# A change to a kernel

A Trainium2 kernel in raw Bass. Each change is traced through the code before it is run; then its result is given, and at the end why.

## The inputs

From the reference program:

~~~python
D_MODEL = 1024
BATCH = 1
SEQ = 512
DEPTH = 1
HEAD_DIM = 64
FOX_HEADS = 6
NSA_HEADS = 4
MOBA_HEADS = 6
FOX_W = FOX_HEADS * HEAD_DIM
NSA_W = NSA_HEADS * HEAD_DIM
MOBA_W = MOBA_HEADS * HEAD_DIM
N_BRANCHES = 3
Q_BLOCK = 128
NSA_Q_BLOCK = 64
MOBA_Q_BLOCK = 32
NSA_CMP_LEN = 32
NSA_CMP_STRIDE = 16
NSA_CMP_HIDDEN = 256
NSA_SEL_LEN = 64
NSA_TOPN = 16
NSA_LOCAL = 2
NSA_WINDOW = 512
MOBA_BLOCK = 256
MOBA_TOPK = 3
N_GROUPS = 4
EXPERTS_PER_GROUP = 4
N_EXPERTS = N_GROUPS * EXPERTS_PER_GROUP
TOPK_IN_GROUP = 2
EXPERT_HIDDEN = 256
RMS_EPS = 1e-6
NEG_INF = -1e30
FORCE_SCORE = 1e9
FORGET_BIAS_SHIFT = 3.0
IN_SPLITS = (FOX_W, FOX_W, FOX_W, FOX_HEADS,
             NSA_W, HEAD_DIM, HEAD_DIM, HEAD_DIM, HEAD_DIM, HEAD_DIM, HEAD_DIM, N_BRANCHES * NSA_HEADS,
             MOBA_W, MOBA_W, MOBA_W,
             N_BRANCHES * D_MODEL)
IN_COLS = sum(IN_SPLITS)
FORGET_COL = 3 * FOX_W
kernel_name = 'hybrid_fox_nsa_moba_hmoe'
_drawn_inputs = setup_inputs
def setup_inputs(seed: int = 0) -> dict:
    key = jax.random.key(seed)
    ks = jax.random.split(key, 21)
    f32 = jnp.float32
    L = DEPTH
    def nrm(k, shape, scale):
        return jax.random.normal(k, shape, f32) * scale
    b_in = nrm(ks[5], (L, IN_COLS), 0.02)
    b_in = b_in.at[:, FORGET_COL:FORGET_COL + FOX_HEADS].add(FORGET_BIAS_SHIFT)
    return {
        'x': nrm(ks[0], (BATCH, SEQ, D_MODEL), 1.0),
        'norm_mix_g': 1.0 + nrm(ks[1], (L, D_MODEL), 0.02),
        'norm_ffn_g': 1.0 + nrm(ks[2], (L, D_MODEL), 0.02),
        'final_norm_g': 1.0 + nrm(ks[3], (D_MODEL,), 0.02),
        'w_in': nrm(ks[4], (L, D_MODEL, IN_COLS), D_MODEL ** -0.5),
        'b_in': b_in,
        'cmp_w1': nrm(ks[6], (L, 2, NSA_CMP_LEN, HEAD_DIM, NSA_CMP_HIDDEN), (NSA_CMP_LEN * HEAD_DIM) ** -0.5),
        'cmp_b1': nrm(ks[7], (L, 2, NSA_CMP_HIDDEN), 0.02),
        'cmp_w2': nrm(ks[8], (L, 2, NSA_CMP_HIDDEN, HEAD_DIM), NSA_CMP_HIDDEN ** -0.5),
        'cmp_pos': nrm(ks[9], (L, 2, NSA_CMP_LEN, HEAD_DIM), 0.02),
        'w_br_fox': nrm(ks[10], (L, FOX_W, D_MODEL), FOX_W ** -0.5),
        'w_br_nsa': nrm(ks[11], (L, NSA_W, D_MODEL), NSA_W ** -0.5),
        'w_br_moba': nrm(ks[12], (L, MOBA_W, D_MODEL), MOBA_W ** -0.5),
        'w_out': nrm(ks[13], (L, D_MODEL, D_MODEL), D_MODEL ** -0.5),
        'w_route_grp': nrm(ks[14], (L, D_MODEL, N_GROUPS), D_MODEL ** -0.5),
        'b_route_grp': nrm(ks[15], (L, N_GROUPS), 0.01),
        'w_route_exp': nrm(ks[16], (L, D_MODEL, N_EXPERTS), D_MODEL ** -0.5),
        'b_route_exp': nrm(ks[17], (L, N_EXPERTS), 0.01),
        'w_exp_gate': nrm(ks[18], (L, N_EXPERTS, D_MODEL, EXPERT_HIDDEN), D_MODEL ** -0.5),
        'w_exp_up': nrm(ks[19], (L, N_EXPERTS, D_MODEL, EXPERT_HIDDEN), D_MODEL ** -0.5),
        'w_exp_down': nrm(ks[20], (L, N_EXPERTS, EXPERT_HIDDEN, D_MODEL), EXPERT_HIDDEN ** -0.5),
    }
def setup_inputs(seed=0):
    import zlib
    import numpy as np
    out = dict(_drawn_inputs(seed))
    spreads = {}
    factors = {'norm_mix_g': 2.755,
     'final_norm_g': 9.002,
     'cmp_b1': 19.604,
     'cmp_pos': 19.351,
     'b_route_grp': 59.992,
     'b_route_exp': 25.616,
     'norm_ffn_g': 5.366}
    for name, (base, spread) in spreads.items():
        noise = np.random.default_rng([zlib.crc32(name.encode()), seed]).standard_normal(out[name].shape)
        drawn = base * np.exp(spread * noise) if base else spread * noise
        out[name] = jnp.asarray(drawn.astype(out[name].dtype))
    for name, factor in factors.items():
        out[name] = (out[name] * factor).astype(out[name].dtype)
    return out
~~~

## The kernel

This version passes the check below. Parts that the changes do not touch are left out, as marked.

~~~python
from contextlib import ExitStack
import concourse.bass as bass
from concourse import mybir
F32 = mybir.dt.float32
F32R = mybir.dt.float32r
BF16 = mybir.dt.bfloat16
I32 = mybir.dt.int32
ALU = mybir.AluOpType
ACT = mybir.ActivationFunctionType
AX_X = mybir.AxisListType.X
P = 128
S = 512
D = 1024
KC = D // P
NB = S // P
HD = 64
FOX_H, NSA_H, MOBA_H = 6, 4, 6
# ... lines 18 to 23 left out
CMP_LEN, CMP_STRIDE, CMP_HID = 32, 16, 256
NCMP = (S - CMP_LEN) // CMP_STRIDE + 1
MOBA_BLOCK = 256
NE, NG, EPG = 16, 4, 4
EH = 256
# ... lines 29 to 33 left out
QSCALE = -(HD ** -0.5)
# ... lines 35 to 38 left out
MRAW, MSPLIT = 12, 4
NPROB, NPROBT, NSUM = 3, 3, 6
# ... lines 41 to 44 left out
R_ALL = R_FFN + KC
R_GATE = 24
def weight_stream():
    loads, pieces = [], []
# ... lines 49 to 52 left out
        for half, (kind, j, runs) in enumerate(pair):
            pieces.append(dict(load=len(loads) - 1, half=half, kind=kind, j=j, k=KC, n=sum(w for _, w in runs)))
    tiles = [tile(k, j, 384 * n + P * j) for n, k in enumerate(("fq", "fk", "fv")) for j in range(3)]
    tiles += [("sm", 0, [(C_FORGET, FOX_H), (C_GATE, 3 * NSA_H)])]
    tiles += [tile("nq", j, C_NSA + P * j) for j in range(2)]
    tiles += [tile(k, 0, C_NSA + 256 + P * n) for n, k in enumerate(("cc", "ss", "sw"))]
    tiles += [tile(k, j, C_MOBA + 384 * n + P * j) for n, k in enumerate(("mq", "mk", "mv")) for j in range(3)]
# ... lines 60 to 73 left out
def column_runs(runs):
    out, at = [], 0
# ... lines 76 to 86 left out
def mixer_order(pieces, units):
    seq, split, tiles = [("COLS", 0)], 0, 0
# ... lines 89 to 100 left out
        kind = pieces[p]["kind"]
# ... lines 102 to 112 left out
        if kind in ("fv", "mv", "ss", "sw"):
            after_tile.append(("VT", p))
# ... lines 115 to 124 left out
        kind, h, i = units[u]
# ... lines 126 to 145 left out
    sm = [pc["kind"] for pc in pieces].index("sm")
# ... lines 147 to 177 left out
def build(nc, x, norm_mix_g, norm_ffn_g, final_norm_g, w_in, b_in, cmp_w1, cmp_b1, cmp_w2, cmp_pos,
          w_br_fox, w_br_nsa, w_br_moba, w_out, w_route_grp, b_route_grp, w_route_exp, b_route_exp,
          w_exp_gate, w_exp_up, w_exp_down, out):
    loads, pieces = weight_stream()
# ... lines 182 to 184 left out
    proj_use, tp_use, o_use, sc_use = {}, {}, {}, {}
    for it in seq:
        kind, a = it
# ... lines 188 to 190 left out
        if kind in ("COLS", "XT", "VT", "SM", "TR", "OT", "CX", "CT"):
            tp_use[it] = len(tp_use)
        if kind in ("PV", "KS", "CH0", "CH1", "CK"):
            o_use[it] = len(o_use)
        if kind == "CO":
            for i in range(NB):
                o_use[("CO", i)] = len(o_use)
# ... lines 198 to 204 stand in the diff
        return "act" if it[0] in ("CT", "COLS") else "dve"
    def o_who(it):
        return "act" if it[0] in ("CH0", "CH1") else "dve"
    def emptied(uses, who):
        n, at = {"act": 0, "dve": 0}, {}
# ... lines 210 to 217 left out
    v_tiles = [it[1] for it in seq if it[0] == "VT"]
# ... lines 219 to 226 left out
        elif it[0] in ("CH0", "CH1"):
# ... lines 228 to 241 left out
    with ExitStack() as ctx:
        def sem(name):
            return ctx.enter_context(nc.semaphore(name))
        def sb(where, name, shape, dt=F32):
            return where.enter_context(nc.sbuf_tensor(name, shape, dt))
# ... lines 247 to 257 left out
        gcol = sb(ctx, "gcol", [P, KC])
        mix = ExitStack()
        hT_hi = sb(mix, "hT_hi", [P, KC, S], F32R)
        hT_lo = sb(mix, "hT_lo", [P, KC, S], F32R)
        w_hi = sb(mix, "w_hi", [P, NSPLIT, 1024], F32R)
        w_lo = sb(mix, "w_lo", [P, NSPLIT, 1024], F32R)
# ... lines 264 to 271 stand in the diff
        master = sb(mix, "master", [P, 2, S])
        foxmask = master[:, 1, :]
        prob = sb(mix, "prob", [P, NPROB, S])
        probT = sb(mix, "probT", [P, NPROBT, S])
        oT_hi = sb(mix, "oT_hi", [P, 5, S], F32R)
        oT_lo = sb(mix, "oT_lo", [P, 5, S], F32R)
        obuf = sb(mix, "obuf", [P, 2, NB, P])
        onsa = sb(mix, "onsa", [P, NB, 2 * P])
        shared = sb(mix, "shared", [P, 4, S])
        vstage = sb(mix, "vstage", [P, 2, S])
        rows = sb(mix, "rows", [P, P])
        cols = sb(mix, "cols", [P, R_ALL])
        halfb = sb(mix, "halfb", [P, 3 * KC])
        sel_head = sb(mix, "sel_head", [P, FOX_H, P], BF16)
# ... lines 286 to 299 stand in the diff
        stat = sb(mix, "stat", [P, 5, NB])
# ... lines 301 to 303 left out
        coef = sb(mix, "coef", [P, 2])
# ... lines 305 to 310 stand in the diff
        ffn = ExitStack()
        m_hi = sb(ffn, "m_hi", [P, MSPLIT, 1024], F32R)
        m_lo = sb(ffn, "m_lo", [P, MSPLIT, 1024], F32R)
        assert 2 * MSPLIT * 1024 == 2 * KC * S and 2 * NSPLIT * 1024 == NRAW * 2048
# ... lines 315 to 360 left out
        xT = h2T[:, :, :].rearrange("p a (b t) -> p (a b) t", t=S)
        mraw = [t[:, n, :] for t in (raw, raw_a, raw_b, raw_c) for n in range(NRAW)]
        x_in = [sem(f"x_in{i}") for i in range(NB)]
        w_landed = [sem(f"w_landed{i}") for i in range(NRAW)]
        (rows_zero, rows_in, small_in, filled, zeroed, const_ready, master_ready, cw_used, hi_done, lo_done,
# ... lines 366 to 377 stand in the diff
         fconst, e_hi, e_lo, e_used, e_tp, e_tp_hi, e_tp_free, sil_done, hid_done, y_done, acc_done,
         nsq_done, nvar_ready, nstd_done, last_root, fgain_pool, fin_act, fin_dve, out_done) = [sem(n) for n in (
# ... lines 380 to 383 left out
             "nsq_done nvar_ready nstd_done last_root fgain_pool fin_act fin_dve out_done").split()]
        (v_in, v_id, v_gath, v_tp, v_xT, v_gu, v_sil, v_hid, v_htp, v_hT, v_y, v_ev, v_out) = [sem(n) for n in (
            "v_in v_id v_gath v_tp v_xT v_gu v_sil v_hid v_htp v_hT v_y v_ev v_out").split()]
        e_landed = [sem(f"e_landed{i}") for i in range(MRAW)]
        xg_in = [sem(f"xg_in{i}") for i in range(2)]
        y_out = [sem(f"y_out{i}") for i in range(2)]
        back_in = [sem(f"back_in{i}") for i in range(NB)]
# ... lines 391 to 408 left out
        def wait_emptied(eng, counts, key, act_sem, dve_sem):
# ... lines 410 to 420 left out
        def wait_proj_emptied(eng, kind, j, d=0):
            wait_emptied(eng, proj_free, (piece_of[(kind, j)], d), proj_act, proj_dve)
# ... lines 423 to 469 left out
        block = ctx.enter_context(nc.Block())
# ... lines 471 to 476 stand in the diff
                sp.dma_start(w_rt[:, :, NG:NG + NE], w_route_exp[0].rearrange("(k p) n -> p k n", p=P),
# ... lines 478 to 492 left out
            sp.dma_start(rows[9:10, 0:FOX_H], b_in[0:1, C_FORGET:C_NSA]).then_inc(rows_in, 16)
            sp.dma_start(rows[9:10, FOX_H:FOX_H + 12], b_in[0:1, C_GATE:C_MOBA]).then_inc(rows_in, 16)
# ... lines 495 to 530 left out
            def gate_up(e, half, n):
                dst = mraw[n].rearrange("p (k n) -> p k n", n=2 * EH)
# ... lines 533 to 572 left out
            with sp.If(extra > 0):
                sp.wait_ge(e_lo, 6 * NE)
                with sp.Fori(0, NOV) as j:
                    e = sp.value_load(ovint[0:1, bass.ds(j, 1)], min_val=0, max_val=NE - 1)
                    sp.wait_ge(v_id, j + 1)
                    for half in range(2):
                        dst = mraw[half].rearrange("p (k n) -> p k n", n=2 * EH)
# ... lines 580 to 593 left out
        def _(pool):
            for t in (ident[:, :], zeros[:, :], foxmask, sel_head[:, :, :], sel_row[:, :, :]):
                pool.memset(t, 0.0).then_inc(zeroed, 1)
            pool.memset(valid[:, :], 1.0).then_inc(zeroed, 1)
# ... lines 598 to 604 stand in the diff
                    pool.dma_start(y_dram[t * P:t * P + P, 512 * half:512 * half + 512], zeros[:, :]
                                   ).then_inc(filled, 16)
            pool.affine_select(out=foxmask, in_=foxmask, compare_op=ALU.is_ge, fill=BIG, base=S - P,
# ... lines 608 to 617 stand in the diff
            pool.affine_select(out=valid[:, :], in_=valid[:, :], compare_op=ALU.is_ge, fill=0.0, base=1 - CMP_LEN,
                               pattern=[[P, NB], [0, NSA_H]], channel_multiplier=1).then_inc(const_ready, 1)
            pool.iota(dist[:, :].bitcast(I32), [[-1, S]], base=S - P, channel_multiplier=1).then_inc(master_ready, 1)
# ... lines 621 to 623 left out
            pool.affine_select(out=dist[:, :], in_=dist[:, :], compare_op=ALU.is_ge, fill=BIG * 256, base=S - P,
                               pattern=[[-1, S]], channel_multiplier=1).then_inc(master_ready, 1)
            pool.wait_ge(tp_done, KC + 1)
# ... lines 627 to 635 left out
            pool.affine_select(out=cmp_mask, in_=cmp_mask, compare_op=ALU.is_ge, fill=BIG,
                               base=1 - CMP_LEN, pattern=[[P, NB], [0, NSA_H], [-CMP_STRIDE, 32]],
                               channel_multiplier=1).then_inc(const_ready, 1)
            made = 0
            for kind, a in seq:
# ... lines 641 to 646 left out
                if kind == "T" and pieces[a]["kind"] == "y" and pieces[a]["j"] >= 4:
                    for dd in range(2):
                        g = 2 * pieces[a]["j"] + dd
                        pool.wait_ge(proj_dve, proj_free[(a, dd)][1])
# ... lines 651 to 707 left out
        def _(act):
# ... lines 709 to 715 left out
            def empty_projection(p):
# ... lines 717 to 720 left out
                bias = halfb[:, j:j + 1] if kind == "g" else cols[:, p:p + 1]
                def lower(dst, n=S, at=0):
# ... lines 723 to 733 stand in the diff
                    else:
                        act.wait_ge(o_done, fox_values_used)
                    lower(kT[0:64, 2 * j, :])
                    upper(kT[64:128, 2 * j + 1, :]).then_inc(proj_act, 1)
# ... lines 738 to 748 stand in the diff
                    upper(vc2[0:64, :])
                    upper(vc2[64:128, 0:S - 1], S - 1, 1).then_inc(proj_act, 1)
                else:
                    b, d = divmod(j - 4, KC)
# ... lines 753 to 756 left out
                    else:
                        act.wait_ge(merged, KC * (b - 1) + d + 1)
                    act.activation(shared[:, j % 4, :], ps[:, :], ACT.Tanh, bias=bias, scale=0.5
                                   ).then_inc(proj_act, 1)
            for it in seq:
                kind, a = it
                if kind == "COLS":
                    act.wait_ge(tp_done, 1)
                    act.activation(cols[:, :], tp_bank[0][:, 0:R_ALL], ACT.Copy).then_inc(tp_act, 1)
                    act.wait_ge(tp_act, 1)
                    act.activation(halfb[:, :], cols[:, R_GATE:R_NORM], ACT.Copy, scale=0.5).then_inc(bias_halved, 1)
                    act.activation(gcol[:, :], cols[:, R_FFN:R_ALL], ACT.Copy).then_inc(bias_halved, 1)
                    act.wait_ge(bias_halved, 2)
                elif kind == "XT":
                    use = tp_use[it]
                    act.wait_ge(tp_done, use + 1)
                    act.activation(hT_hi[:, a, :], xt_bank(a)[:, :], ACT.Copy,
                                   scale=cols[:, R_NORM + a:R_NORM + a + 1]).then_inc(tp_hi, 1)
                elif kind == "H":
                    ld = ("w", pieces[a]["load"])
                    act.wait_ge(w_landed[slot(ld)], landings[ld])
                    if a >= NSPLIT:
# ... lines 779 to 786 stand in the diff
                    act.wait_ge(sm_act, 1)
                    act.activation(prob[0:FOX_H, 2, :], prob[0:FOX_H, 1, :], ACT.Ln, bias=1.0).then_inc(sm_act, 1)
# ... lines 789 to 797 left out
                elif kind == "TR" and tp_who(it) == "act":
                    use, n = tp_use[it], unit_width(a)
                    act.wait_ge(tp_done, use + 1)
                    if a >= NPROBT:
                        act.wait_ge(o_done, o_use[("PV", a - NPROBT)] + 1)
                    act.activation(probT[:, a % NPROBT, 0:n], tp_bank[use % 2][:, 0:n], ACT.Copy).then_inc(tp_act, 1)
                elif kind == "OT":
                    b, pair = a
                    act.wait_ge(tp_done, tp_use[it] + 1)
# ... lines 807 to 810 left out
                elif kind in ("CH0", "CH1"):
                    kv, use = int(kind[2]), o_use[it]
                    act.wait_ge(o_done, use + 1)
                    act.wait_ge(tp_done, tp_use[("TR", n_fox - 1)] + 1)
# ... lines 815 to 819 left out
                elif kind == "CT":
                    act.wait_ge(tp_done, tp_use[it] + 1)
# ... lines 822 to 840 left out
            def split_hi(r, i, k):
                m = pc_mod(r, k)
                act.wait_ge(e_landed[m // 2 % MRAW], 32 * (m // (2 * MRAW) + 1) + 32 * i)
                if m >= MSPLIT:
                    act.wait_ge(e_used, pc_no(r, i, k) - MSPLIT + 1)
                act.activation(m_hi[:, m % MSPLIT, :], mraw[m // 2 % MRAW][:, 1024 * (m % 2):1024 * (m % 2) + 1024],
                               ACT.Copy).then_inc(e_hi, 1)
            def rows_hi(r, i):
                for half in range(2):
                    act.wait_ge(e_tp, rows_use(r, i) + half + 1)
                    act.activation(xT_hi[:, r % 2, 4 * half:4 * half + 4, :], four(use_bank(rows_use(r, 0) + half)),
                                   ACT.Copy).then_inc(e_tp_hi, 1)
            def hidden_hi(r, i):
                act.wait_ge(e_tp, hidden_use(r, i) + 1)
                act.activation(hidT_hi[:, r % 2, :, :], two(use_bank(3 * r)), ACT.Copy).then_inc(e_tp_hi, 1)
# ... lines 856 to 860 left out
            def store_y(r, i):
# ... lines 862 to 868 left out
                dst = y_dram.rearrange("(t p) d -> t p d", p=P)[bass.ds(expert(r, i), 1)]
                act.dma_start(dst.rearrange("a p d -> (a p) d"), y_sb[:, r % 2, :]).then_inc(y_out[r % 2], 16)
            def store_rows(i):
                act.wait_ge(gained, NB + i + 1)
                act.wait_ge(root_ready, 1)
                act.activation(h2[:, i, :], h2[:, i, :], ACT.Copy, scale=fstat[:, 3, i:i + 1]).then_inc(h2_ready, 1)
                act.wait_ge(h2_ready, i + 1)
                act.dma_start(h2_dram[i * P:i * P + P, :], h2[:, i, :]).then_inc(h2_out, 16)
            def act_opening():
# ... lines 878 to 883 left out
                split_hi(0, 0, 2)
                store_rows(1)
                split_hi(0, 0, 3)
# ... lines 887 to 896 stand in the diff
                hidden_hi(r - 1, i)
                split_hi(r, i, 5)
                split_hi(r, i, 6)
                silu(r, i)
                if not is_last(r, i):
                    rows_hi(r + 1, i)
                split_hi(r, i, 7)
# ... lines 904 to 911 left out
            with act.If(extra > 0):
                with act.Fori(0, NOV) as j:
# ... lines 914 to 916 left out
                    dst = y_dram.rearrange("(t p) d -> t p d", p=P)[bass.ds(j + NE, 1)]
                    act.dma_start(dst.rearrange("a p d -> (a p) d"), y_sb[:, 0, :]).then_inc(v_out, 16)
# ... lines 919 to 936 left out
        def _(dve):
            steps = [0]
            def link(ins):
                steps[0] += 1
                ins.then_inc(link_dve, 1)
                dve.wait_ge(link_dve, steps[0])
# ... lines 943 to 949 left out
            for i in range(NB):
                var, std, root, t = [stat[:, n, i:i + 1] for n in (1, 2, 3, 4)]
                dve.wait_ge(sq_done, i + 1)
                dve.tensor_scalar(var, stat[:, 0, i:i + 1], 1.0 / D, EPS, ALU.mult, ALU.add).then_inc(var_ready, 1)
# ... lines 954 to 957 left out
            def empty_projection(p):
                pc = pieces[p]
                kind, j = pc["kind"], pc["j"]
                if kind == "y":
                    for d in range(2):
# ... lines 963 to 966 left out
                        dst = m_sb[:, g % KC, :] if g < KC else gate
                        dve.scalar_tensor_tensor(out=dst, in0=gate, scalar=1.0, in1=proj_bank[use % 2][:, :],
                                                 op0=ALU.add, op1=ALU.mult).then_inc(proj_dve, 1)
# ... lines 970 to 973 left out
                if kind == "sm":
                    n = pc["n"]
                    dve.tensor_scalar(sm_sb, ps[0:n, :], cols[0:n, p:p + 1], None, ALU.add).then_inc(proj_dve, 1)
# ... lines 977 to 984 stand in the diff
                a, t, l = prob[0:FOX_H, 0, :], prob[0:FOX_H, 1, :], prob[0:FOX_H, 2, :]
                link(dve.tensor_scalar(a, f, -1.0, None, ALU.mult))
                dve.tensor_tensor(a, a, f, ALU.min).then_inc(abs_ready, 1)
                dve.wait_ge(tp_done, tp_use[it] + 1)
                n = FOX_H + 3 * NSA_H
                dve.tensor_copy(gates[:, :, :], tp_bank[tp_use[it] % 2][:, 0:NB * n].rearrange(
                    "p (i n) -> p i n", n=n)[:, :, FOX_H:n]).then_inc(tp_dve, 1)
                dve.wait_ge(sm_act, 2)
                link(dve.scalar_tensor_tensor(out=t, in0=f, scalar=0.0, in1=l, op0=ALU.min, op1=ALU.subtract))
                dve.wait_ge(const_ready, 3)
# ... lines 995 to 1003 stand in the diff
                dve.reciprocal(gates[:, :, :], gates[:, :, :]).then_inc(gates_ready, 1)
            def values_to_tokens(it):
                p, use = it[1], tp_use[it]
                kind, j = pieces[p]["kind"], pieces[p]["j"]
                dve.wait_ge(tp_done, use + 1)
# ... lines 1009 to 1013 left out
                else:
                    dve.tensor_copy(nv_sb[:, 0 if kind == "ss" else 1, :, :], src[:, :, 64:128]).then_inc(tp_dve, 1)
            def shift_scores(u):
                kind, h, i = units[u]
# ... lines 1018 to 1024 stand in the diff
                    dve.wait_ge(master_ready, N_MASTER0 + mh + 1)
                    m = master[:, mh % 2, :]
                if u >= NPROB:
                    dve.wait_ge(tp_done, tp_use[("TR", u - NPROB)] + 1)
                if u >= 4:
                    dve.wait_ge(exp_done, u - 3)
                dve.tensor_tensor_reduce(prob[:, u % NPROB, 0:n], sc_bank[use % 2][:, 0:n], m[:, S - n:S], 1.0, 3e38,
                                         ALU.add, ALU.min, negmax[:, u % 4:u % 4 + 1]).then_inc(shifted, 1)
            def output(u):
# ... lines 1034 to 1037 left out
                if kind in "fm":
                    dve.wait_ge(o_done, use + 1)
                    pair = h // 2 + (0 if kind == "f" else 3)
                    if pair >= 2:
                        b = (0 if pair - 2 < 3 else 2, (pair - 2) % 3)
                        dve.wait_ge(tp_done, tp_use[("OT", b)] + 1)
                    dve.tensor_scalar(obuf[:, pair % 2, i, HD * (h % 2):HD * (h % 2) + HD], ps,
                                      rinv[:, u % 2:u % 2 + 1], None, ALU.mult).then_inc(o_dve, 1)
                else:
# ... lines 1047 to 1054 left out
                    dst = onsa[:, i, HD * h:HD * h + HD]
                    dve.scalar_tensor_tensor(out=dst, in0=ps, scalar=coef[:, u % 2:u % 2 + 1], in1=dst, op0=ALU.mult,
                                             op1=ALU.add).then_inc(o_dve, 1)
            for it in seq:
# ... lines 1059 to 1066 left out
                elif kind == "H":
                    dve.wait_ge(hi_done, a + 1)
                    dve.tensor_tensor(piece_split(w_lo, a), piece_raw(a), piece_split(w_hi, a).bitcast(F32),
                                      ALU.subtract).then_inc(lo_done, 1)
                elif kind == "T" and pieces[a]["kind"] != "o":
                    if proj_who((a, 0)) == "dve":
                        empty_projection(a)
                    if pieces[a]["kind"] == "sm":
                        wait_proj_emptied(dve, "sm", 0)
                elif kind == "SM":
                    forget_gate(it)
                elif kind == "VT":
                    values_to_tokens(it)
                elif kind == "KS":
                    wait_proj_emptied(dve, "mk", a)
                    for h in range(2):
# ... lines 1083 to 1089 stand in the diff
                    shift_scores(a)
                elif kind == "TR" and tp_who(it) == "dve":
                    use, n = tp_use[it], unit_width(a)
                    dve.wait_ge(tp_done, use + 1)
                    if a >= NPROBT:
                        dve.wait_ge(o_done, o_use[("PV", a - NPROBT)] + 1)
                    dve.tensor_copy(probT[:, a % NPROBT, 0:n], tp_bank[use % 2][:, 0:n]).then_inc(tp_dve, 1)
                elif kind == "PV":
                    output(a)
                elif kind == "OT":
                    b, pair = a
                    dve.wait_ge(tp_hi, KC + 1 + [o[1] for o in seq if o[0] == "OT"].index(a))
                    dve.tensor_tensor(oT_lo[:, o_chunk(b, pair), :], tp_bank[tp_use[it] % 2][:, :],
                                      oT_hi[:, o_chunk(b, pair), :].bitcast(F32), ALU.subtract).then_inc(tp_dve, 1)
# ... lines 1104 to 1113 left out
                elif kind == "CX":
                    dve.wait_ge(tp_done, tp_use[it] + 1)
                    dve.tensor_copy(hidc[:, :, 0:NCMP], tp_bank[tp_use[it] % 2][:, 0:P].rearrange(
                        "p (n c) -> p n c", n=4)[:, :, 0:NCMP]).then_inc(tp_dve, 1)
                elif kind == "CK":
# ... lines 1119 to 1127 stand in the diff
                elif kind == "CS":
# ... lines 1129 to 1135 stand in the diff
                    dve.tensor_tensor(groups, groups, mn.unsqueeze(2).broadcast_to([P, 16, 32]), ALU.subtract
                                      ).then_inc(c_centered, 1)
                    dve.wait_ge(c_exp, 1)
                    link(dve.tensor_reduce(sm, groups, AX_X, ALU.add))
                    link(dve.reciprocal(rs, sm))
# ... lines 1141 to 1152 left out
                elif kind == "XA":
                    if a == 0:
                        dve.wait_ge(x_again, 16 * NB)
                    for i in range(NB):
                        dve.wait_ge(out_blocks, NB * a + i + 1)
                        part = x1[:, i, 512 * a:512 * a + 512]
                        dve.tensor_tensor(part, part, bank[4 * a + i][:, :], ALU.add).then_inc(x1_ready, 1)
# ... lines 1160 to 1171 left out
            def split_lo(r, i, k):
                m = pc_mod(r, k)
                dve.wait_ge(e_hi, pc_no(r, i, k) + 1)
                dve.tensor_tensor(m_lo[:, m % MSPLIT, :], mraw[m // 2 % MRAW][:, 1024 * (m % 2):1024 * (m % 2) + 1024],
                                  m_hi[:, m % MSPLIT, :].bitcast(F32), ALU.subtract).then_inc(e_lo, 1)
# ... lines 1177 to 1275 left out
            def rows_lo(r, i):
                for half in range(2):
                    dve.wait_ge(e_tp_hi, rows_use(r, i) + half + 1)
                    dst = (r % 2, slice(4 * half, 4 * half + 4))
                    dve.tensor_tensor(xT_lo[:, dst[0], dst[1], :], four(use_bank(rows_use(r, 0) + half)),
                                      xT_hi[:, dst[0], dst[1], :].bitcast(F32), ALU.subtract).then_inc(e_tp_free, 1)
            def hidden_lo(r, i):
                dve.wait_ge(e_tp_hi, hidden_use(r, i) + 1)
                dve.tensor_tensor(hidT_lo[:, r % 2, :, :], two(use_bank(3 * r)),
                                  hidT_hi[:, r % 2, :, :].bitcast(F32), ALU.subtract).then_inc(e_tp_free, 1)
# ... lines 1286 to 1291 left out
            def weights_and_further_tiles():
# ... lines 1293 to 1302 left out
                link(dve.tensor_reduce(ovcnt[:, 0:NOV], ovmap[:, :].rearrange("p (j e) -> p j e", j=NOV), AX_X, ALU.add))
                link(dve.tensor_scalar(ovcnt[:, 0:NOV], ovcnt[:, 0:NOV], float(NE - 1), None, ALU.min))
                link(dve.tensor_copy(ovcnt[:, NOV:NOV + 1], upto[:, NE - 1:NE]))
                dve.tensor_copy(ovint[:, :], ovcnt[:, :]).then_inc(ov_ready, 1)
# ... lines 1307 to 1316 stand in the diff
                hidden_lo(r - 1, i)
                split_lo(r, i, 5)
                split_lo(r, i, 6)
                hidden(r, i)
                if not is_last(r, i):
                    rows_lo(r + 1, i)
# ... lines 1323 to 1345 left out
            def add_results(i):
                dve.wait_ge(back_in[i], 32)
                for c, w in enumerate((w_a, w_b)):
                    dve.scalar_tensor_tensor(out=x1[:, i, :], in0=gathered(i, c), scalar=w[:, i:i + 1],
                                             in1=x1[:, i, :], op0=ALU.mult, op1=ALU.add).then_inc(acc_done, 1)
# ... lines 1351 to 1373 left out
        def _(pe):
# ... lines 1375 to 1398 left out
            def project(p):
# ... lines 1400 to 1402 left out
                if pc["kind"] == "o":
                    half, k0 = pc["j"] // 4, 2 * (pc["j"] % 4)
                    last = k0 == KC - 2
                    for kk, i in [(kk, i) for i in range(NB) for kk in range(2)] if last else [
                            (kk, i) for kk in range(2) for i in range(NB)]:
                        k, t = k0 + kk, slice(P * i, P * i + P)
                        if half == 0:
                            pe.wait_ge(m_split, k + 1)
                        ins = three(bank[4 * half + i][:, :], hT_hi[:, k, t], hT_lo[:, k, t], wh[:, kk, :],
                                    wl[:, kk, :], k == 0, k == KC - 1)
                        if k == KC - 1:
                            ins.then_inc(out_blocks, 1)
                    if not last:
                        ins.then_inc(out_mm, 1)
# ... lines 1417 to 1434 left out
            def scores(u):
                kind, h, i = units[u]
                if u == 0:
# ... lines 1438 to 1444 stand in the diff
                if u == n_fox + 2 * NSA_H * NB:
# ... lines 1446 to 1456 stand in the diff
                    ins = pe.matmul(ps[:, 0:n], sel_head[:, h, :], csplit[:, 0:n], start=False, stop=True)
                elif extra_:
                    ins = pe.matmul(ps[:, 0:MOBA_BLOCK], penalty[:, h // 2, P * (i - 2):P * (i - 1)],
                                    sel_row[:, h % 2, :], start=False, stop=True, skip_group_check=True)
                ins.then_inc(sc_done, 1)
            def transposed(u):
# ... lines 1463 to 1467 left out
                ins.then_inc(tp_done, 1)
            def values(u):
                kind, h, i = units[u]
                if i == 0:
                    tile = {"f": "fv", "m": "mv", "s": "ss", "w": "sw"}[kind]
                    wait_tp_emptied(pe, ("VT", piece_of[(tile, h // 2 if kind in "fm" else 0)]))
# ... lines 1474 to 1487 left out
            pe.wait_ge(const_ready, 1)
            for it in seq:
# ... lines 1490 to 1568 left out
                elif kind == "CX":
# ... lines 1570 to 1574 left out
                    ins.then_inc(tp_done, 1)
                elif kind == "CK":
# ... lines 1577 to 1581 left out
                    for hh in range(2):
                        ins = pe.matmul(ps[0:NCMP, 64:64 + HD], hidc[:, 2 + hh, 0:NCMP], w2c[:, 2 + hh, :],
                                        start=(hh == 0), stop=(hh == 1))
                    ins.then_inc(o_done, 1)
                elif kind == "CS":
                    wait_emptied(pe, o_free, ("CK", 0), o_act, o_dve)
                    ps = take_sc(it)
# ... lines 1589 to 1595 stand in the diff
                    pe.wait_ge(c_exp, 1)
                    ps = take_tp(it)
                    for i in range(NB):
                        ins = pe.transpose(ps[:, P * i:P * i + P], probc[:, P * i:P * i + P], ident[:, :])
                    ins.then_inc(tp_done, 1)
# ... lines 1601 to 1625 left out
            def turn_rows(r, i):
                pe.wait_ge(xg_in[r % 2], 16 * (2 * i + r // 2 + 1))
                for half in range(2):
                    use = rows_use(r, i) + half
                    if not (r == 0):
                        pe.wait_ge(e_tp_free, use - 1)
                    for c in range(4):
                        k = 4 * half + c
                        ins = pe.transpose(use_bank(rows_use(r, 0) + half)[:, P * c:P * c + P],
                                           xg[:, r % 2, P * k:P * k + P], ident[:, :])
                    ins.then_inc(e_tp, 1)
# ... lines 1637 to 1655 left out
            def down(r, i, k, last=False):
# ... lines 1657 to 1662 left out
                for half in range(2):
                    cs = slice(512 * half, 512 * half + 512)
                    ins = three(y_bank(r, half)[:, :], hidT_hi[:, r % 2, k, :], hidT_lo[:, r % 2, k, :],
                                m_hi[:, m % MSPLIT, cs], m_lo[:, m % MSPLIT, cs], k == 0, k == 1)
                ins.then_inc(e_used, 1)
            def pe_opening():
# ... lines 1669 to 1675 stand in the diff
                turn_hidden(r - 1, i)
                gate_up(r, i, 2)
                gate_up(r, i, 3)
                if not is_last(r, i):
                    turn_rows(r + 1, i)
# ... lines 1681 to 1732 left out
~~~

## The check

Each version is built for the chip and then run in the instruction-level simulator with its race detector on. The run must end, and the outputs must be finite and agree with the reference within bounds. A version can fail by a data race, a semaphore race, a deadlock, NaN or inf, wrong values, a read of memory that it has not written, or a refusal by the build. The simulator fills memory that was never written with NaN and refuses most reads of bytes that still belong to an earlier tile.

## Change 1, to the kernel above

~~~diff
--- before.py
+++ after.py
@@ -198,7 +198,7 @@
         if kind in ("QK", "CS"):
             sc_use[it] = len(sc_use)
     def proj_who(key):
-        return "dve" if pieces[key[0]]["kind"] in ("fq", "nq", "mq", "sm", "y") else "act"
+        return "dve" if pieces[key[0]]["kind"] in ("fq", "nq", "mq", "sm", "y", "ss", "sw") else "act"
     def tp_who(it):
         if it[0] == "TR":
             return "act" if units[it[1]][2] in (0, 2) else "dve"
@@ -264,8 +264,9 @@
         xm = sb(mix, "xm", [P, NB * D])
         qT = sb(mix, "qT", [P, 3, S])
         kT = sb(mix, "kT", [P, 6, S])
-        nqT = sb(mix, "nqT", [P, 2, S])
-        nkT = sb(mix, "nkT", [P, 4, S])
+        nq2 = sb(mix, "nq2", [P, NSA_H, S], F32R)
+        nk_hi = sb(mix, "nk_hi", [P, 2, S], F32R)
+        nk_lo = sb(mix, "nk_lo", [P, 2, S], F32R)
         v_sb = sb(mix, "v_sb", [P, NB, 384])
         nv_sb = sb(mix, "nv_sb", [P, 2, NB, HD])
         dist = sb(mix, "dist", [P, S])
@@ -286,14 +287,13 @@
         sel_row = sb(mix, "sel_row", [P, 2, MOBA_BLOCK], BF16)
         penalty = sb(mix, "penalty", [P, 3, MOBA_BLOCK], BF16)
         csplit = sb(mix, "csplit", [P, S], BF16)
-        cmid = sb(mix, "cmid", [FOX_H, S], BF16)
         sm_sb = onsa[0:FOX_H + 3 * NSA_H, 0:2, :].rearrange("p a b -> p (a b)")
         gates = sb(mix, "gates", [P, NB, 3 * NSA_H])
         ksum = sb(mix, "ksum", [P, 3, 2])
-        w2c = sb(mix, "w2c", [P, 4, HD])
         hidc = sb(mix, "hidc", [P, 4, 32])
+        cmid = probT[0:FOX_H, 0, 0:S // 2].bitcast(BF16)
         hidn = prob[0:NCMP, 0, :].rearrange("p (a h) -> p a h", a=2)
-        kcp = sb(mix, "kcp", [P, 2, 32])
+        kcp = sb(mix, "kcp", [P, 32])
         vbd = sb(mix, "vbd", [P, NSA_H * HD])
         cstat = sb(mix, "cstat", [P, 4, 16])
         valid = sb(mix, "valid", [P, 16])
@@ -305,6 +305,7 @@
         mix.close()
         x_sb = xm[:, :].rearrange("p (b d) -> p b d", b=NB)
         m_sb = xm[:, :].rearrange("p (k t) -> p k t", k=KC)
+        w2c = m_sb[:, 1, 0:4 * HD].rearrange("p (a d) -> p a d", a=4)
         cmp_mask = m_sb[:, 0, :]
         kc2, vc2, probc, pcT = shared[:, 0, :], shared[:, 1, :], shared[:, 0, :], shared[:, 1, :]
         cblk = shared[:, 2:4, :].rearrange("p a (c n) -> p (a c) n", n=32)
@@ -366,12 +367,12 @@
          proj_done, proj_act, proj_dve, tp_done, tp_act, tp_dve, tp_hi, sc_done, shifted, exp_done, o_done,
          o_act, o_dve, sq_done, std_done, var_ready, x_scaled, bias_halved, abs_ready, sm_act, sm_gates,
          gates_ready, c_ready, ksum_ready, cblk_ready, c_shifted, c_centered, c_exp, merged, m_hi_done,
-         m_split, out_mm, out_blocks, link_dve) = [sem(n) for n in (
+         m_split, out_mm, out_blocks, nq_staged, nq_hi, nk_hi_done, link_dve) = [sem(n) for n in (
              "rows_zero rows_in small_in filled zeroed const_ready master_ready cw_used hi_done lo_done "
              "proj_done proj_act proj_dve tp_done tp_act tp_dve tp_hi sc_done shifted exp_done o_done "
              "o_act o_dve sq_done std_done var_ready x_scaled bias_halved abs_ready sm_act sm_gates "
              "gates_ready c_ready ksum_ready cblk_ready c_shifted c_centered c_exp merged m_hi_done "
-             "m_split out_mm out_blocks link_dve").split()]
+             "m_split out_mm out_blocks nq_staged nq_hi nk_hi_done link_dve").split()]
         (x_again, g_in, x1_ready, fsq_done, fvar_ready, fstd_done, root_ready, gained, h2_ready, h2_out, rtp_done,
          rt_act, rt_dve, lgT_ready, lgT_done,
          logits_mm, lg_centered, lg_exp, sel_ready, pos_mm, onehot_ready, ids_mm, ids_ready, ov_ready,
@@ -471,6 +472,7 @@
         @block.sync
         def _(sp):
             def small_loads():
+                sp.wait_ge(tp_done, KC + 1)
                 sp.dma_start(w2c[:, :, :], cmp_w2[0].rearrange("a (k p) d -> p (a k) d", p=P)).then_inc(small_in, 16)
                 sp.dma_start(w_rt[:, :, 0:NG], w_route_grp[0].rearrange("(k p) n -> p k n", p=P),
                               allow_slow_non_contiguous=True).then_inc(small_in, 16)
@@ -598,7 +600,7 @@
             pool.wait_ge(zeroed, 6)
             pool.affine_select(out=ident[:, :], in_=ident[:, :], compare_op=ALU.not_equal, fill=1.0, base=0,
                                pattern=[[-1, P]], channel_multiplier=1).then_inc(const_ready, 1)
-            for t in (kT[:, :, :], csplit[:, :], nkT[:, :, :], penalty[:, :, :], kcp[:, :, :], vbd[:, :]):
+            for t in (kT[:, :, :], csplit[:, :], penalty[:, :, :], kcp[:, :], vbd[:, :]):
                 pool.memset(t, 0.0).then_inc(const_ready, 1)
             for t in range(NE, NE + NOV):
                 for half in range(2):
@@ -608,10 +610,10 @@
                                pattern=[[-1, S]], channel_multiplier=1).then_inc(const_ready, 1)
             for n in range(3):
                 v = sel_head[32 * n:32 * n + 32, :, :]
-                pool.wait_ge(const_ready, 8 + n)
+                pool.wait_ge(const_ready, 7 + n)
                 pool.affine_select(out=v, in_=v, compare_op=ALU.not_equal, fill=1.0, base=0,
                                    pattern=[[-1, FOX_H], [0, P]], channel_multiplier=1).then_inc(const_ready, 1)
-            pool.wait_ge(const_ready, 11)
+            pool.wait_ge(const_ready, 10)
             pool.affine_select(out=sel_row[:, :, :], in_=sel_row[:, :, :], compare_op=ALU.not_equal, fill=1.0,
                                base=0, pattern=[[-1, 2], [0, MOBA_BLOCK]], channel_multiplier=1
                                ).then_inc(const_ready, 1)
@@ -723,11 +725,11 @@
                     return act.activation(dst, ps[0:64, at:at + n], ACT.Identity, bias=bias[0:64])
                 def upper(dst, n=S, at=0):
                     return act.activation(dst, ps[64:128, at:at + n], ACT.Identity, bias=bias[64:128])
-                def stage_values():
+                def stage_values(done=proj_act):
                     n = v_tiles.index(p)
                     if n >= 2:
                         act.wait_ge(tp_done, tp_use[("VT", v_tiles[n - 2])] + 1)
-                    act.activation(vstage[:, n % 2, :], ps[:, :], ACT.Identity, bias=bias).then_inc(proj_act, 1)
+                    act.activation(vstage[:, n % 2, :], ps[:, :], ACT.Identity, bias=bias).then_inc(done, 1)
                 if kind in ("fk", "mk"):
                     if kind == "fk":
                         act.wait_ge(const_ready, 2)
@@ -738,11 +740,10 @@
                 elif kind in ("fv", "mv"):
                     stage_values()
                 elif kind in ("ss", "sw"):
-                    n = 0 if kind == "ss" else 2
-                    act.wait_ge(const_ready, 4)
-                    lower(nkT[0:64, n, :])
-                    lower(nkT[64:128, n + 1, :])
-                    stage_values()
+                    n = 0 if kind == "ss" else 1
+                    lower(nk_hi[0:64, n, :])
+                    lower(nk_hi[64:128, n, :])
+                    stage_values(done=nk_hi_done)
                 elif kind == "cc":
                     lower(kc2[0:64, :])
                     lower(kc2[64:128, 0:S - 1], S - 1, 1)
@@ -779,8 +780,13 @@
                         wait_piece_used(act, a - NSPLIT)
                     act.activation(piece_split(w_hi, a), piece_raw(a), ACT.Copy).then_inc(hi_done, 1)
                 elif kind == "T" and pieces[a]["kind"] not in ("y", "o"):
-                    if proj_who((a, 0)) == "act":
+                    if proj_who((a, 0)) == "act" or pieces[a]["kind"] in ("ss", "sw"):
                         empty_projection(a)
+                    elif pieces[a]["kind"] == "nq":
+                        j = pieces[a]["j"]
+                        act.wait_ge(nq_staged, j + 1)
+                        act.activation(nq2[0:64, 2 * j, :], vstage[0:64, 1, :], ACT.Copy)
+                        act.activation(nq2[64:128, 2 * j + 1, :], vstage[64:128, 1, :], ACT.Copy).then_inc(nq_hi, 1)
                 elif kind == "SM":
                     act.wait_ge(abs_ready, 1)
                     act.activation(prob[0:FOX_H, 1, :], prob[0:FOX_H, 0, :], ACT.Exp).then_inc(sm_act, 1)
@@ -887,10 +893,11 @@
                 store_rows(2)
                 store_rows(3)
                 rows_hi(0, 0)
-                for k in range(MSPLIT, MSPLIT + 3):
-                    split_hi(0, 0, k)
+                split_hi(0, 0, MSPLIT)
+                rows_hi(1, 0)
+                split_hi(0, 0, MSPLIT + 1)
+                split_hi(0, 0, MSPLIT + 2)
                 silu(0, 0)
-                rows_hi(1, 0)
             def act_round(r, i):
                 split_hi(r, i, 3)
                 split_hi(r, i, 4)
@@ -977,8 +984,27 @@
                     return
                 if kind == "mq":
                     dve.wait_ge(o_done, fox_values_used)
-                dst = nqT if kind == "nq" else qT
-                dve.tensor_scalar(dst[:, j, :], ps[:, :], cols[:, p:p + 1], QSCALE, ALU.add, ALU.mult
+                if kind in ("ss", "sw"):
+                    n = 0 if kind == "ss" else 1
+                    dve.wait_ge(nk_hi_done, n + 1)
+                    for at in (0, 64):
+                        ins = dve.scalar_tensor_tensor(out=nk_lo[at:at + 64, n, :], in0=ps[0:64, :],
+                                                       scalar=cols[0:64, p:p + 1], in1=nk_hi[0:64, n, :].bitcast(F32),
+                                                       op0=ALU.add, op1=ALU.subtract)
+                    ins.then_inc(proj_dve, 1)
+                    return
+                if kind == "nq":
+                    if j == 0:
+                        dve.wait_ge(tp_done, tp_use[("VT", v_tiles[1])] + 1)
+                    dve.tensor_scalar(vstage[:, 1, :], ps[:, :], cols[:, p:p + 1], QSCALE, ALU.add, ALU.mult
+                                      ).then_inc(nq_staged, 1)
+                    dve.wait_ge(nq_hi, j + 1)
+                    for at, to, h in ((0, 64, 2 * j), (64, 0, 2 * j + 1)):
+                        ins = dve.tensor_tensor(nq2[to:to + 64, h, :], vstage[at:at + 64, 1, :],
+                                                nq2[at:at + 64, h, :].bitcast(F32), ALU.subtract)
+                    ins.then_inc(proj_dve, 1)
+                    return
+                dve.tensor_scalar(qT[:, j, :], ps[:, :], cols[:, p:p + 1], QSCALE, ALU.add, ALU.mult
                                   ).then_inc(proj_dve, 1)
             def forget_gate(it):
                 f = sm_sb[0:FOX_H, :]
@@ -995,9 +1021,9 @@
                 link(dve.tensor_tensor_scan(a, zeros[0:FOX_H, :], t, 0.0, ALU.add, ALU.add))
                 link(dve.tensor_copy(csplit[0:FOX_H, :], a))
                 link(dve.tensor_tensor(t, a, csplit[0:FOX_H, :], ALU.subtract))
-                link(dve.tensor_copy(cmid[:, :], t))
-                link(dve.tensor_tensor(l, t, cmid[:, :], ALU.subtract))
-                dve.tensor_copy(csplit[32:32 + FOX_H, :], cmid[:, :])
+                link(dve.tensor_copy(cmid, t))
+                link(dve.tensor_tensor(l, t, cmid, ALU.subtract))
+                dve.tensor_copy(csplit[32:32 + FOX_H, :], cmid)
                 dve.tensor_copy(csplit[64:64 + FOX_H, :], l).then_inc(c_ready, 1)
                 dve.wait_ge(sm_gates, 1)
                 link(dve.tensor_scalar(gates[:, :, :], gates[:, :, :], 1.0, None, ALU.add))
@@ -1018,7 +1044,7 @@
                 n, use = unit_width(u), sc_use[("QK", u)]
                 dve.wait_ge(sc_done, use + 1)
                 if kind == "f":
-                    dve.wait_ge(const_ready, 8)
+                    dve.wait_ge(const_ready, 7)
                     m = foxmask
                 else:
                     mh = master_heads.index(("s" if kind in "sw" else "m", h))
@@ -1083,7 +1109,7 @@
                         ins = dve.tensor_reduce(ksum[:, a, h:h + 1], kT[:, 2 * a + h, 0:MOBA_BLOCK], AX_X, ALU.add)
                     ins.then_inc(ksum_ready, 1)
                     dve.wait_ge(o_done, o_use[it] + 1)
-                    dve.wait_ge(const_ready, 5)
+                    dve.wait_ge(const_ready, 4)
                     dve.tensor_scalar(penalty[0:2, a, :], o_bank[o_use[it] % 2][0:2, 0:MOBA_BLOCK],
                                       QSCALE * MOBA_BLOCK * INVALID_SCORE, BIG, ALU.is_gt, ALU.mult).then_inc(o_dve, 1)
                 elif kind == "QK":
@@ -1119,9 +1145,9 @@
                     use = o_use[it]
                     ps = o_bank[use % 2]
                     dve.wait_ge(o_done, use + 1)
-                    dve.wait_ge(const_ready, 7)
-                    dve.tensor_copy(kcp[0:64, 0, 0:NCMP], ps[0:64, 0:NCMP])
-                    dve.tensor_copy(kcp[64:128, 1, 0:NCMP], ps[0:64, 0:NCMP])
+                    dve.wait_ge(const_ready, 6)
+                    for at in (0, 64):
+                        dve.tensor_copy(kcp[at:at + 64, 0:NCMP], ps[0:64, 0:NCMP])
                     for h in range(NSA_H):
                         ins = dve.tensor_copy(vbd[32 * h:32 * h + NCMP, HD * h:HD * h + HD], ps[0:NCMP, 64:64 + HD])
                     ins.then_inc(o_dve, 1)
@@ -1129,7 +1155,7 @@
                     groups = probc.rearrange("p (g n) -> p g n", n=32)
                     mn, sm, rs, co = [cstat[:, n, :] for n in range(4)]
                     dve.wait_ge(sc_done, sc_use[it] + 1)
-                    dve.wait_ge(const_ready, 14)
+                    dve.wait_ge(const_ready, 13)
                     dve.tensor_tensor(probc, sc_bank[sc_use[it] % 2][:, :], cmp_mask, ALU.add).then_inc(c_shifted, 1)
                     dve.wait_ge(c_shifted, 1)
                     link(dve.tensor_reduce(mn, groups, AX_X, ALU.min))
@@ -1307,10 +1333,11 @@
             def dve_opening():
                 rows_lo(0, 0)
                 weights_and_further_tiles()
-                for k in range(MSPLIT, MSPLIT + 3):
-                    split_lo(0, 0, k)
+                split_lo(0, 0, MSPLIT)
+                rows_lo(1, 0)
+                split_lo(0, 0, MSPLIT + 1)
+                split_lo(0, 0, MSPLIT + 2)
                 hidden(0, 0)
-                rows_lo(1, 0)
             def dve_round(r, i):
                 split_lo(r, i, 3)
                 split_lo(r, i, 4)
@@ -1438,7 +1465,7 @@
                     for key in (("fq", 2), ("fk", 2)):
                         wait_proj_emptied(pe, *key)
                     pe.wait_ge(c_ready, 1)
-                    pe.wait_ge(const_ready, 11)
+                    pe.wait_ge(const_ready, 10)
                 if u == n_fox:
                     for key in (("nq", 1), ("ss", 0), ("sw", 0)):
                         wait_proj_emptied(pe, *key)
@@ -1446,11 +1473,16 @@
                     for key in (("mq", 2), ("mk", 2)):
                         wait_proj_emptied(pe, *key)
                     wait_emptied(pe, o_free, ("KS", 2), o_act, o_dve)
-                    pe.wait_ge(const_ready, 12)
+                    pe.wait_ge(const_ready, 11)
                 n = unit_width(u)
                 ps = take_sc(("QK", u))
-                q = (qT if kind in "fm" else nqT)[:, h // 2, P * i:P * i + P]
-                k = kT[:, h, 0:n] if kind in "fm" else nkT[:, (0 if kind == "s" else 2) + h % 2, 0:n]
+                if kind in "sw":
+                    branch, own = "sw".index(kind), slice(HD * (h % 2), HD * (h % 2) + HD)
+                    pe.matmul(ps[:, 0:n], nq2[:, h, P * i:P * i + P], nk_hi[:, branch, 0:n], start=True, stop=False)
+                    pe.matmul(ps[:, 0:n], nq2[own, h, P * i:P * i + P], nk_lo[own, branch, 0:n], start=False,
+                              stop=True).then_inc(sc_done, 1)
+                    return
+                q, k = qT[:, h // 2, P * i:P * i + P], kT[:, h, 0:n]
                 extra_ = kind == "f" or (kind == "m" and i >= 2)
                 ins = pe.matmul(ps[:, 0:n], q, k, start=True, stop=kind != "f")
                 if kind == "f":
@@ -1589,7 +1621,7 @@
                     for i in range(NB):
                         for h in range(NSA_H):
                             c = 32 * (NSA_H * i + h)
-                            ins = pe.matmul(ps[:, c:c + 32], nqT[:, h // 2, P * i:P * i + P], kcp[:, h % 2, :],
+                            ins = pe.matmul(ps[:, c:c + 32], nq2[:, h, P * i:P * i + P].bitcast(F32), kcp[:, :],
                                             start=True, stop=True)
                     ins.then_inc(sc_done, 1)
                 elif kind == "CT":
@@ -1669,7 +1701,8 @@
                 turn_rows(0, 0)
                 for k in range(4):
                     gate_up(0, 0, k)
-                turn_rows(1, 0)
+                    if k == 1:
+                        turn_rows(1, 0)
             def pe_round(r, i):
                 gate_up(r, i, 0)
                 gate_up(r, i, 1)
~~~

### Trace

**Step 1. Hunks in order.**
- `proj_who`: "ss" and "sw" move from act to dve, so their bank releases count on `proj_dve`.
- `nqT`/`nkT` become `nq2` [P,4,512], `nk_hi` and `nk_lo` [P,2,512], all F32R.
- `cmid` becomes a BF16 view of `probT[0:6,0,0:256]`; `w2c` becomes `m_sb[:,1,0:256]`; `kcp` becomes [P,32].
- New semaphores `nq_staged`, `nq_hi`, `nk_hi_done`.
- `small_loads` waits for `tp_done` KC+1.
- Pool drops one memset; `const_ready` waits fall by one.
- Act: `stage_values(done)`, ss/sw write `nk_hi`, and nq gets a copy stage through `vstage[:,1]`.
- DVE: lo parts of ss/sw and nq; `cmid` uses; CK writes.
- PE: NSA scores become two matmuls; CS reads `nq2` as F32.
- FFN opening: `rows_hi(1,0)`, `rows_lo(1,0)` and `turn_rows(1,0)` move earlier.

**Step 2. `const_ready` counts.** ident 1, kT 2, csplit 3, penalty 4, kcp 5, vbd 6, foxmask 7, sel_head 8, 9, 10, sel_row 11, valid 12, cmp_mask 13. The waits: pool 7+n gives 7, 8, 9, then 10; DVE foxmask 7, penalty 4, CK 6, CS 13; PE 10 and 11; kT 2 and csplit 3 unchanged. All agree. The removed `act.wait_ge(const_ready, 4)` guarded the nkT memset only. `nk_hi` has no memset, and both 64-row halves are fully written by `lower`, so nothing is unwritten.

**Step 3. Does the score arithmetic hold?** For j=0, h=0: `nq2[0:64,0]` is hi (Act) and `nq2[64:128,0]` is lo (DVE, `at=0,to=64`). For h=1, hi sits in rows 64..127 and lo in rows 0..63. The last trip, j=1, fills h=2 and 3. The first matmul over 128 rows against duplicated `nk_hi` gives (hi+lo)·k_hi. The second, over `own` (rows 0 for even h, 64 for odd), gives q_hi·k_lo. Only lo·lo is missing, which is negligible. Start/stop flags are True/False, then False/True, on one region: one group, overwritten and then added. Operands are F32R on both sides, each written under that dtype.

In CS, rows hi+lo meet `kcp` with the same key in both halves, so the product is q·k. Column 31 stays zero from the memset.

**Step 4. Row-tile question.** The 64-row matmul follows a full-array one into the same bank. The Trainium skill's PSUM page reports collisions for different row tiles of one tiling mode. Here one operand spans all rows and so includes the other's row group, and successive score units each start with a full-row matmul. That page's measured case is not this one. It is noted as residual.

**Step 5. `vstage[:,1]` reuse by nq.** If the VT sequence follows tile order, `v_tiles` begin fv0, fv1, fv2, ss, sw, with slots 0, 1, 0, 1, 0. nq0's write waits `tp_done` of VT fv1, so slot 1 has been read. `nq_staged` 1 lets Act copy both halves and raise `nq_hi` 1. DVE waits for it, then reads `vstage` and `nq2`; its own earlier write is also ordered through that round trip. nq1's rewrite comes after `nq_hi` 1 and after DVE's own reads, and waits for `nq_hi` 2 in turn.

Can ss's `stage_values` (slot 1, Act) overwrite while DVE still subtracts nq1? Act's printed wait is only VT fv1. The tiles run nq0, nq1, cc, ss. If projections alternate over `proj_bank[use % 2]`, as the y line shows, nq1 and ss share a bank. PE may project ss only after nq1's `proj_dve`, which sits on the last subtraction. Act reads ss only after that projection. It is ordered transitively; the PE wait itself lies in left-out lines, though bank reuse already needs it.

**Step 6. ss and sw.** Act writes `nk_hi` twice, then `vstage`, and raises `nk_hi_done` to 1, then 2. DVE waits n+1, then reads the same PSUM bank, so the two readers do not overlap. The second subtraction raises `proj_dve`, once per piece as `emptied` assigns. The score wait on ("ss",0) and ("sw",0) therefore covers `nk_hi` and `nk_lo`. In the subtraction in0 is PSUM and in1 SBUF; the scalar starts at 0 like in1. For nq both SBUF inputs start at the same partition, 0 or 64, so the VectorE quadrant hazard does not arise. Act blocks at nq for DVE, and DVE at ss for Act. Both walk `seq` in one order and each awaited item is no later, so no cycle appears.

**Step 7. `cmid` in `probT`.** 256 fp32 view as 512 BF16, matching `csplit`. The first TR write into slot 0 needs fox unit 0's scores, and PE waits `c_ready` at u==0. `c_ready` rides on the DVE instruction behind the last `cmid` read on a strict-FIFO engine. Closed.

**Step 8. `w2c` in xm.** Elements 512..767 belong to x block 0. COLS plus eight XT make `tp_done` 9 = KC+1, so every transpose of x has finished before the DMA. The later overwriter is y's g=1 by DVE. Its neighbour `m_sb[:,0]` holds `cmp_mask` until CS, and DVE's CK step waits for the matmuls on `w2c`, so y following CS closes it.

Could the SP wait block loads that XT needs? The printed row loads stand outside `small_loads`, but its call site is left out. Nothing printed makes XT depend on a later load. PE's `small_in` wait is also unseen.

**Step 9. FFN opening.** PE runs `gate_up` 0 and 1, then `turn_rows(1,0)`, then 2 and 3. `turn_rows` waits `xg_in[1]` 16 and `e_tp_free` 1 and 2, supplied by `rows_lo(0,0)`. `split_hi(0,0,4)` needs `e_used` 1, from `gate_up` 0. `rows_hi(1,0)` needs the turned rows, behind only `gate_up` 1. Then pieces 5 and 6 need `e_used` 2 and 3. `gate_up` 2 and 3 need pieces 2 and 3, split before piece 4. No cycle. No other `e_tp` use falls between, so use numbers stand. The steady round also turns rows r+1 without a wait on silu r, which fits banks apart from gate/up.

**Step 10. Space.** Old: 4096+8192+1024+1024+256 = 14592 bytes. New: 8192+4096+4096+128 = 16512. Growth is 1920 bytes; the total cannot be formed. The mixer tensors behind `kT` shift under the feed-forward overlay, whose declarations are mostly left out.

**Step 11. Weighing.** No printed line yields a certain fault. The riskiest new access is ss's write of `vstage[:,1]` against nq1's subtraction, closed by `ins.then_inc(proj_dve, 1)` on that subtraction together with the two-bank projection rotation. Residual risks are the SP wait's position, the space and overlay shift, and the 64-row matmul. A pass is forecast.

Verdict before the run: it passes the check (chance of passing: 75 in 100).

### Result

The version failed with a data race.

~~~text
RaceCondition: Single-core race (core 0)
WRITE(vstage) without proper synchronization with prior op READ(vstage) which is DVE instruction #71, but this WRITE is only synchronized with DVE instructions through #70.
Prior Instruction I-2343 : DVE TensorTensor wait:S[nq_hi]>=1 out=[dt.float32r@nq2_set+131072:[[2048, 64], [1, 512]]] in=[dt.float32@vstage_set+512:[[1024, 64], [1, 512]], dt.float32@nq2_set:[[2048, 64], [1, 512]]] op=AluOpType.subtract 
Current Instruction I-2350 : DVE TensorScalarPtr wait:S[proj_done]>=12 out=[dt.float32@vstage_set+512:[[1024, 128], [1, 512]]] in=[dt.float32@bank1_set:[[512, 128], [1, 512]], dt.float32@cols_set+11:[[100, 128], [1, 1]], -0.125] op0=AluOpType.add reverse0=False op1=AluOpType.mult reverse1=False apply_transpose=False is_tensor_scalar_addr=False is_scalar_tensor_tensor=False is_tensor_tensor_scan=False negate_second_output=False  update:S[nq_staged]++1
~~~

## Trying a fix

The message names two DVE instructions. I-2343 is nq0's first `tensor_tensor`: it waits for `nq_hi` 1, reads `vstage[0:64, 1, :]` and writes `nq2[64:128, 0, :]`. I-2350 is nq1's `tensor_scalar`, which waits for `proj_done` 12 and rewrites `vstage[:, 1, :]`. It is synchronised through DVE #70; the read is #71. `nq_hi` 1 orders only Act's copies and nq0's staging write before the later work, because Act raises it before the subtractions. Step 5 took program order for the rest, but that does not wait for completion. The staging added in the nq branch sets the race off. Before nq1 stages, DVE must wait for the increment on nq0's second subtraction, which follows both reads. `wait_proj_emptied` names that count without a new semaphore or increment. ss's overwrite is already ordered, likely through the two-bank rotation.

~~~diff
--- before.py
+++ after.py
@@ -997,4 +997,6 @@
                     if j == 0:
                         dve.wait_ge(tp_done, tp_use[("VT", v_tiles[1])] + 1)
+                    else:
+                        wait_proj_emptied(dve, "nq", 0)
                     dve.tensor_scalar(vstage[:, 1, :], ps[:, :], cols[:, p:p + 1], QSCALE, ALU.add, ALU.mult
                                       ).then_inc(nq_staged, 1)
~~~

For j=1 DVE waits for nq0's `proj_dve`, raised by an instruction already issued ahead of it, so the wait cannot deadlock and covers both subtractions of nq0. No count, byte or arithmetic changes. The same helper already serves DVE for "sm". What remains is what the race may have hidden: the bank and overlay use of the moved row turns, the `w2c` load in `xm`, and the 64-row matmul. These rest partly on left-out lines. Chance of passing: 80 in 100.

The patched version passed the check.

The pass confirms that nq1's rewrite lacked a wait for nq0's reads and that `wait_proj_emptied(dve, "nq", 0)` supplies it; the patched version was not run on a chip. It cures the fault and keeps the whole change. The body of `wait_emptied` and the counts in `proj_free` stand in left-out lines, so that the helper awaits the right count is shown by the pass and not by the printed code. The try's word on ss rests on a rotation in left-out lines.

## Why change 1 failed

The deciding rule is the checker's: a later write on DVE is ordered after an earlier DVE read only by an explicit drain between them or by a wait on DVE that the read's completion precedes, directly or through other engines, and program order alone does not count. The run shows that one wait on the release of the second subtraction covers both.

Whether a chip would be harmed is not shown by the run: the Trainium skill's VectorE page measures stale same-engine reads after writes, while the case here is a write after a read with another subtraction between. The earlier kernel wrote `nqT[:, j, :]` directly, without a shared staging slot.

The trace in hindsight. Step 5 visited the exact place and closed it wrongly: "nq1's rewrite comes after `nq_hi` 1 and after DVE's own reads". The second half took issue order on DVE for completion. The step then followed `proj_dve` from the last subtraction to PE and Act for `ss`, but never asked whether DVE itself awaits it before the j=1 write.

The printed code showed the need. `link` makes DVE wait for its own instruction, and the lo loop ended in a bare `ins.then_inc(proj_dve, 1)` followed by `return`. Counting tiles gives `nq` 0 and 1 as pieces 10 and 11, in different banks by the rotation the step relied on, so piece 11's projection does not pass through piece 10's release.

Step 11 carried the error over: it named the `ss` write of `vstage[:,1]` as riskiest, though the rewrite inside `nq` came first. The residual risks it listed brought no fault when the patched version ran.

To carry over. When a loop gains a staging buffer that one engine rewrites and also reads, check that, before the write of the next trip, the engine has an explicit drain after the last read of this trip, or awaits a semaphore whose increment comes after that read has completed, directly or through another engine. Program order on DVE does not satisfy the checker, and neither does a wait on an increment raised before that read, such as `nq_hi` 1.
